# A change to a kernel

A Trainium2 kernel in raw Bass. Each change is traced through the code before it is run; then its result is given, and at the end why.

## The inputs

From the reference program:

~~~python
D_MODEL = 1024
BATCH = 1
SEQ = 1024
DEPTH = 1
D_MIX = D_MODEL
M_HEADS = 4
M_DH = 96
M_W = M_HEADS * M_DH
M_CHUNK = 64
M_CONV = 4
A_HEADS = 6
A_KV = 2
A_DH = 64
A_W = A_HEADS * A_DH
A_KVW = A_KV * A_DH
WINDOW = 128
S_HEADS = 4
S_DH = 64
S_W = S_HEADS * S_DH
S_BLOCK = 128
EPS = 1e-6
SPLITS = (M_W, M_W, M_HEADS, M_HEADS, M_W,
          A_W, A_KVW, A_KVW, A_W,
          S_W, S_W, S_W, S_W)
N_IN = int(sum(SPLITS))
OFFSETS = tuple(int(o) for o in np.cumsum(SPLITS)[:-1])
DEPTH_2 = 2
N_EVEN = (DEPTH_2 + 1) // 2
N_ODD = DEPTH_2 // 2
NSA_HEADS = 8
HEAD_DIM = 64
KV_GROUPS = 2
HEADS_PER_GROUP = NSA_HEADS // KV_GROUPS
N_BRANCH = 3
CMP_BLOCK = 32
CMP_STRIDE = 16
CMP_HIDDEN = 128
SEL_BLOCK = 64
SEL_TOPK = 8
WINDOW_2 = 512
Q_BLOCK = 128
FORCE_BONUS = 1e4
NEG = -1e30
POOL_WIDTH = D_MODEL // 2
POOL_WINDOWS = (2, 4, 8, 16)
POOL_GROUPS = len(POOL_WINDOWS)
POOL_GROUP_DIM = POOL_WIDTH // POOL_GROUPS
NSA_WIDTH = NSA_HEADS * HEAD_DIM
CONV_WIDTH = 31
def setup_inputs(seed=0):
    out = dict(first_inputs(seed))
    for name, value in second_inputs(seed + 1).items():
        if name != "x":
            out[name + "_2"] = value
    return out
def setup_inputs(seed=0):
    import zlib
    import numpy as np
    out = dict(_drawn_inputs(seed))
    spreads = {}
    factors = {'g_post': 2.948,
     'm_conv_b': 6.396,
     'm_b_i': 64.0,
     'm_norm_g': 4.623,
     'm_skip': 7.615,
     'a_sinks': 43.937,
     'cmp_pos_k_2': 29.645,
     'conv_b_pw1_2': 6.078,
     'conv_b_dw_2': 3.332,
     'conv_ln_b_2': 6.388,
     'conv_b_pw2_2': 3.951,
     'cmp_pos_v_2': 3.131}
    for name, (base, spread) in spreads.items():
        noise = np.random.default_rng([zlib.crc32(name.encode()), seed]).standard_normal(out[name].shape)
        drawn = base * np.exp(spread * noise) if base else spread * noise
        out[name] = __import__('jax').numpy.asarray(drawn.astype(out[name].dtype))
    for name, factor in factors.items():
        out[name] = (out[name] * factor).astype(out[name].dtype)
    return out
~~~

## The kernel

This version passes the check below. Parts that the changes do not touch are left out, as marked.

~~~python
import concourse.bass as bass
from concourse import mybir
from contextlib import ExitStack
F32 = mybir.dt.float32
F32R = mybir.dt.float32r
ALU = mybir.AluOpType
ACT = mybir.ActivationFunctionType
AX = mybir.AxisListType
P = 128
S = 1024
D = 1024
KC = D // P
TB = S // P
EPS = 1e-6
# ... lines 15 to 17 left out
M_H, M_D, M_CONV = 4, 96, 4
# ... lines 19 to 27 left out
VGW = M_W + 2 * M_H
# ... lines 29 to 36 left out
N_EVEN, N_ODD = 16, 15
# ... lines 38 to 43 left out
SLOT = KC * VGW
(V_C, V_BMOD, V_GPRE, V_GPOST, V_MIX, V_FFN, V_BPW1, V_BDW, V_LNG, V_LNB, V_BPW2) = (
    0, 8, 32, 40, 48, 64, 80, 96, 104, 112, 120)
V_WDW, V_FINAL = 128, 376
V_CW, V_CB, V_NG, V_SKIP, V_PS = 384, 400, 404, 408, 412
V_POS = 416
N_COLS = 448
# ... lines 51 to 54 left out
def build(nc, x, c, w_mod, b_mod, g_pre, g_post, w_in, m_conv_w, m_conv_b, m_wq, m_wk, m_b_i, m_b_f,
# ... lines 56 to 60 left out
    with ExitStack() as ctx:
# ... lines 62 to 64 left out
        def place(name, shape, offset, dtype=F32):
            size = 4
            for n in shape[1:]:
                size *= n
            assert offset + size <= ARENA, name
            return nc.alloc_sbuf_tensor_at(name, shape, dtype, offset=base + offset)
        def sem(name):
            return ctx.enter_context(nc.semaphore(name))
        A_RING = 4 * KC * S
        A_SC = A_RING + 4 * 2 * SLOT
        A_SMALL = A_SC + 4 * 4 * S
        A_MAIN = A_SMALL + 4352
        A_BIG = A_MAIN + 4 * KC * S
        A_DISTS = A_BIG + 4 * FC * S
        xt = place("xt", [P, KC, S], 0)
        qt = place("qt", [P, N_H, S], 0, F32R)
        ring = place("ring", [P, 2, SLOT], A_RING)
        ring_parts = place("ring_parts", [P, 2, SLOT], A_RING, F32R)
        sc = place("sc", [P, 4, S], A_SC)
        cols = place("cols", [P, N_COLS], A_SMALL)
        ident = place("ident", [P, P], A_SMALL + 1792)
        ones = place("ones", [P, P], A_SMALL + 2304)
        stat = place("stat", [P, 16, 4], A_SMALL + 2816)
        misc = place("misc", [P, 288], A_SMALL + 3072)
        ht = place("ht", [P, KC, S], A_MAIN)
# ... lines 90 to 107 left out
        PASSES = ((0, 0), (1, 0), (0, 1))
# ... lines 109 to 111 left out
        ps = ctx.enter_context(nc.psum_tensor("ps", [P, 4096], F32))
        def bank(b, n=1):
            return ps[:, 512 * b:512 * (b + n)]
        def part(a, shape=None, parts=P):
            n = 1
            for s_ in shape:
                n *= s_
            v = big[0:parts, a:a + n]
            if len(shape) == 2:
                return v.rearrange("p (a b) -> p a b", a=shape[0])
            if len(shape) == 3:
# ... lines 123 to 131 stand in the diff
        gated_parts = [place("gated_high", [P, 5, S], A_BIG + 4 * 9216, F32R), place("gated_low", [P, 5, S], A_BIG, F32R)]
        mz = part(5120, (M_H, S), M_D)
        mz_packed = part(5120, (3, S))
# ... lines 135 to 148 left out
        xr = place("xr", [P, KC, S], A_BIG + 4 * 14336)
        hin = [h_part[0], place("hin_low", [P, KC, S], A_BIG + 4 * 14336, F32R)]
        mvg_raw = part(0, (KC * VGW,))
        mvg = [place("mvg_high", [P, KC * VGW], A_BIG + 4 * KC * VGW, F32R)[:, :],
               place("mvg_low", [P, KC * VGW], A_BIG, F32R)[:, :]]
        cu = place("cu", [M_D, M_H, S], 0)
        mu = place("mu", [M_D, 2, S + 3], 4 * 4096)
# ... lines 156 to 225 left out
        s.par_in = sem("par_in")
# ... lines 227 to 230 left out
        s.tr_done = sem("tr_done")
        s.cols_ok = sem("cols_ok")
        s.c_act = sem("c_act")
        s.mod_done = sem("mod_done")
        s.x_put = sem("x_put")
        s.par_up = sem("par_up")
        s.mod_used = sem("mod_used")
        s.c_in = sem("c_in")
# ... lines 239 to 244 left out
        s.h_mul = sem("h_mul")
        s.h_hi = sem("h_hi")
        s.h_ok = sem("h_ok")
# ... lines 248 to 268 left out
        s.w_hi = sem("w_hi")
        s.w_split = sem("w_split")
# ... lines 271 to 279 left out
        s.g_out = sem("g_out")
# ... lines 281 to 309 left out
        s.mvg_in = sem("mvg_in")
        s.raw_in = sem("raw_in")
        s.big_hi = sem("big_hi")
        s.big_split = sem("big_split")
        s.d_done = sem("d_done")
        s.conv_done = sem("conv_done")
# ... lines 316 to 332 left out
        s.x_spilled = sem("x_spilled")
# ... lines 334 to 362 left out
        wide_in = [sem("wide_in%d" % i) for i in range(5)]
# ... lines 364 to 369 left out
        T_IN = len(tiles)
        T_MU, T_MZ, T_AZ, T_SZ, T_AQ, T_AK, T_SK, T_SQ = (T_IN + n for n in (0, 4, 8, 11, 13, 16, 17, 19))
# ... lines 372 to 390 left out
        def splits(t):
            return sum(SPLIT[0:t + 1])
        def freed(t):
            if t - 2 in (T_MIX + 6, T_MIX + 7):
                return s.u_split, A_UNITS + 3 * SETS
            if SPLIT[t - 2]:
# ... lines 397 to 403 stand in the diff
            return s.out_odd if t % 2 else s.out_even
        def raw_of(t):
            return ring[:, t % 2, 0:KC * P]
        def parts_of(t):
            return [ring_parts[:, t % 2, KC * P * (1 + p_):KC * P * (2 + p_)] for p_ in range(2)]
        def slot(t, parts=P):
            return ring[0:parts, t % 2, :]
# ... lines 411 to 415 left out
        def stage(eng, name):
            eng.drain().then_inc(s.stage_end, 1)
            eng.wait_ge(s.stage_end, 4 * (STAGES.index(name) + 1))
        J_IN = 0
# ... lines 420 to 515 left out
        N_PAR = 21
# ... lines 517 to 520 left out
        H_OK = {0: 0, 2: 8, 4: 16, 5: 24}
# ... lines 522 to 543 left out
        DOWN_PIECES = [(i, j, min(2, SETS - j)) for i in range(7) for j in range(0, SETS, 2) if i > 1 or j < SETS - 1]
# ... lines 545 to 554 left out
        def stored(l, set_):
            return 32 * ((SETS // 2 + (set_ % 2 == 0)) * l + set_ // 2 + 1)
        def f_slot(q):
# ... lines 558 to 564 stand in the diff
            return ring[:, n, 0:KC * GC] if n < 2 else late[:, n - 2, :]
        def f_split(l, q):
            return UNITS * l + unit_of(q // 2, "3" + "gu"[q % 2]) + 1
        def f_before(q):
            return max(n for n in range(q) if f_slot(n) == f_slot(q))
# ... lines 570 to 620 left out
        x_kept = nc.dram_tensor("x_kept", [P, KC, S], F32)[:, :, :]
        block = ctx.enter_context(nc.Block())
        @block.sync
        def _(sp):
            def load(dst, src, arrived):
                sp.dma_start(dst, src).then_inc(arrived, 16)
            load(misc[:, 8:16], c[0].rearrange("(p k) -> p k", p=P), s.c_in)
            for half in range(2):
# ... lines 629 to 642 stand in the diff
                w, at, pairs = tile_of(t, KC, sum(n for _, n in pieces)), 0, []
                for c0, n in pieces:
# ... lines 645 to 666 stand in the diff
            sp.wait_ge(s.ht_copied, 2 * M_H)
            av_v = av_raw.rearrange("p (k n) -> p k n", k=KC)
            load(av_v[:, :, 0:A_KVW], win_v[:, :, C_AK + A_KVW:C_AK + 2 * A_KVW], s.raw_in)
# ... lines 670 to 682 left out
            for i in range(KC):
                t = T_OUT + i
                tile(t, (tile_of(t, 5, P), w_out[0][M_W:D, P * i:P * i + P].rearrange("(k p) n -> p k n", p=P)))
                if i == 3:
                    sp.wait_ge(s.stage_end, 4 * (STAGES.index("attended") + 1))
# ... lines 688 to 691 left out
            for at, kind in enumerate(NIN_TILES):
# ... lines 693 to 702 left out
                if at == 1:
                    sp.wait_ge(s.g_out, J_OUT + 8)
                    for w1, src in zip(cmp_w1, (cmp_k_w1_2, cmp_v_w1_2)):
                        load(w1, src[0].rearrange("(i q) n -> q i n", q=P), s.raw_in)
                elif at == 2:
                    sp.wait_ge(s.raw_in, 64)
# ... lines 709 to 717 left out
            def ffn_tiles(l):
# ... lines 719 to 728 left out
                def hidden_rows(n):
                    i, j, count = DOWN_PIECES[n]
                    if n >= 2:
                        i_, j_, count_ = DOWN_PIECES[n - 2]
                        sp.wait_ge(s.x_split, B_UNITS * l + SETS * i_ + j_ + count_)
# ... lines 734 to 772 left out
                sp.wait_ge(rows_out[1], stored(l, SETS - 2))
                sp.wait_ge(s.u_split, f_split(l, 2 * SETS - 3))
# ... lines 775 to 795 left out
            for i in range(KC):
                t = T_PW2 + i
                if i < 2:
                    sp.wait_ge((s.gate_out, s.up_out)[i], N_PW + KC)
                tile(t, (tile_of(t, KC, P), p2_v[:, :, P * i:P * i + P]))
            ffn_tiles(1)
            for t in range(TB):
                sp.wait_ge(out_copied(t), t // 2 + 1)
                load(out[0].rearrange("(t p) d -> p t d", p=P)[:, t, :], ht[:, t, :], rows_out[t % 2])
            for j in range(2):
                sp.wait_ge(rows_out[j], stored(1, SETS - 1 - j) + 16 * TB // 2)
        @block.tensor
        def _(pe):
# ... lines 809 to 811 left out
            def group(j):
                if j >= 2:
                    pe.wait_ge(g_free[j % 2], j // 2)
                return bank(2 * (j % 2), 2)
            def feature_chunk(j, w, kk, src, m, norm=None, between=None):
                o = group(j)
                for half in range(2):
                    if half and between is not None:
                        between()
                    for k in range(kk):
                        if norm is not None and half == 0:
                            pe.wait_ge(s.h_ok, H_OK[norm] + k + 1)
                        last = mm(o[0:m, 512 * half:512 * half + 512], w(k), src(k)[:, 512 * half:512 * half + 512],
                                  start=k == 0, stop=k == kk - 1)
                last.then_inc(s.g_out, 1)
            def used():
                pe.drain().then_inc(s.w_used, 1)
            def spread(n):
                pe.wait_ge(s.rs_made, n + 1)
                o = 2048 if n == 2 else 3072
                for t in range(TB):
# ... lines 833 to 857 stand in the diff
                    last = mm(ps[:, 3072 + t:3073 + t], sc[:, 2, P * t:P * t + P], ones[:, 0:1], start=True, stop=True)
                last.then_inc(s.sum_done, 1)
# ... lines 860 to 870 stand in the diff
            hs = lambda k: ht[:, k, :]
            j = [J_IN]
            def wide(t, n, c0, m, count, norm=None):
                w = tile_of(t, KC, n)
                for i in range(count):
                    feature_chunk(j[0], lambda k: w[:, k, c0 + m * i:c0 + m * i + m], KC, hs, m,
                                  norm if i == 0 else None)
                    j[0] += 1
            def tokens(t, n, c0, m, per, stride):
                w = tile_of(t, KC, n)
                for i in range(TB // per):
# ... lines 882 to 886 left out
                    last.then_inc(s.g_out, 1)
                    j[0] += 1
            def gates_turned():
                pe.wait_ge(g_free[1], (J_IN + 5) // 2 + 1)
# ... lines 891 to 895 left out
            def rows_turned():
                pe.wait_ge(s.rows_acted, 2)
                pe.wait_ge(g_free[0], (J_IN + 6) // 2 + 1)
# ... lines 899 to 903 left out
            def split_of(t, width):
                hi, lo = (w[:, 0:KC * width].rearrange("p (k n) -> p k n", k=KC) for w in parts_of(t))
                return lambda p_, k: (hi, lo)[p_][:, k, :]
            def split_chunk(j_, t, m, norm=None, between=None):
                pe.wait_ge(s.w_split, splits(t))
                w, o = split_of(t, m), group(j_)
                order = [(half, k) for half in range(2) for k in range(KC)]
                if norm is not None:
                    order = [(half, k) for k in range(KC) for half in range(2)]
                for half, k in order:
                    if norm is not None and half == 0:
                        pe.wait_ge(s.h_ok, H_OK[norm] + k + 1)
                    if between is not None and half and k == 0:
                        between()
                    for p_, (wp_, rp_) in enumerate(PASSES):
                        last = mm(o[0:m, 512 * half:512 * half + 512], w(wp_, k), hin[rp_][:, k, 512 * half:512 * half + 512],
                                  start=k == 0 and p_ == 0, stop=k == KC - 1 and p_ == 2)
                last.then_inc(s.g_out, 1)
            def split_tokens(j_, pair, n, count, parts):
                pe.wait_ge(s.big_split, count)
                hi, lo = (w.rearrange("p (k n) -> p k n", k=KC) for w in pair)
                for i in range(TB // 2):
# ... lines 926 to 931 left out
                    last.then_inc(s.g_out, 1)
            def filled(n):
                f, k = n // 8, n % 8
                m, o, _ = filling(f)
                t = T_MZ + f // 2
                if k == 0:
                    if f % 2 == 0:
                        pe.wait_ge(s.w_split, splits(t))
# ... lines 940 to 955 left out
            def fill(count):
                for _ in range(count):
                    filled(fills[0])
                    fills[0] += 1
            def queries_keys(t):
# ... lines 961 to 972 left out
                last.then_inc(s.qk_done, 1)
                for h in range(M_H):
# ... lines 975 to 983 stand in the diff
            split_chunk(J_IN + 7, T_MU + 3, M_D)
            fill(16)
            rows_turned()
            fill(2)
# ... lines 988 to 999 left out
            for t in range(TB):
# ... lines 1001 to 1019 left out
                fill(FILLED(t) - fills[0])
                pe.wait_ge(s.ms_weighted, t + 1)
                for h in range(M_H):
# ... lines 1023 to 1029 stand in the diff
                if n >= 2:
                    pe.wait_ge(s.ht_copied, n - 1)
                for b in range(4):
                    last = pe.transpose(ps[0:M_D, 2048 + 512 * (n % 2) + P * b:2048 + 512 * (n % 2) + P * b + P],
                                        mv[:, 4 * half + b, h, 0:M_D], ident[:, :])
                last.then_inc(s.ht_done, 1)
                fill(2)
            fill(8 * FILLS - fills[0])
# ... lines 1038 to 1044 left out
            def first_parts(n):
# ... lines 1046 to 1049 left out
                if k == 0:
                    if f == 0:
                        pe.wait_ge(s.big_split, 5)
                    if f % 4 == 0:
                        pe.wait_ge(s.w_split, splits(t))
# ... lines 1055 to 1232 left out
            def piece_of(un, b):
                p_ = un.piece + b // 4
# ... lines 1235 to 1297 left out
            def split_passes(t, banks, ready=None, count=0, freeing=False):
                pe.wait_ge(s.w_split, splits(t))
                hi, lo = (w.rearrange("p (k n) -> p k n", k=KC) for w in parts_of(t))
# ... lines 1301 to 1456 left out
        def _(a):
            f = a.activation
            chained = [0]
            def chain(ins):
                chained[0] += 1
                ins.then_inc(s.act_chain, 1)
                a.wait_ge(s.act_chain, chained[0])
            def load(dst, src, arrived):
                a.dma_start(dst, src).then_inc(arrived, 16)
# ... lines 1466 to 1470 left out
            a.wait_ge(s.c_in, 16)
            f(misc[:, 8:16], misc[:, 8:16], ACT.Silu).then_inc(s.c_act, 1)
# ... lines 1473 to 1502 left out
            def root(n, eps=EPS):
                if n == 5:
                    a.wait_ge(s.ln_sum, KC // 2)
                else:
                    a.wait_ge(s.sum_done, n - (n > 5))
                f(root_sum, ps[:, 3072:3072 + TB], ACT.Sqrt, bias=eps, scale=1.0 / D).then_inc(s.rs_ready, 1)
            a.wait_ge(s.x_in, 32)
            for t in range(TB):
                last = f(xr[:, t, :] if t < 5 else sc[:, t - 5, :], big[:, D * t:D * t + D], ACT.Square, accum_out=x_square_sums[:, t:t + 1])
            chain(last)
            f(root_sum, x_square_sums, ACT.Sqrt, bias=EPS, scale=1.0 / D).then_inc(s.rs_ready, 1)
            for k in range(KC):
# ... lines 1515 to 1531 stand in the diff
                        a.wait_ge(s.g_rooted, 7 + j - J_NV)
                    else:
                        a.wait_ge(s.g_out, j + 1)
                    src = bank(2 * (j % 2), 2)[0:m, :]
                    for i, (o, func) in enumerate(zip(outs, funcs)):
                        piece = src
                        if per:
                            piece = src[:, 0:per * stride].rearrange("p (b n) -> p b n", b=per)
                            piece = piece[:, :, pieces[i][0]:pieces[i][1]]
                        if len(o.shape) == 4:
                            piece = piece.rearrange("p b (h d) -> p b h d", h=o.shape[2])
                        last = f(o, piece, func, scale=scale)
                    last.then_inc(g_free[j % 2], 1)
                    j += 1
                return j
            w8 = A_D ** -0.5
            cp = lambda o, fn=ACT.Copy, sc_=1.0, m=P: ([o], m, 0, 0, None, [fn], sc_)
            def silu(h):
                a.wait_ge(s.conv_done, h + 1)
                f(cu[:, h, :], cu[:, h, :], ACT.Silu, bias=cols[0:M_D, V_CB + h:V_CB + h + 1]).then_inc(s.cu_ok, 1)
            copied = [0]
            def fill_copies(upto):
                while copied[0] < upto // 8:
# ... lines 1555 to 1557 left out
                    f(z, bank(o)[0:m, :], ACT.Copy).then_inc(s.fill_free, 1)
                    copied[0] += 1
                    if n % 2:
# ... lines 1561 to 1572 stand in the diff
            a.wait_ge(s.rows_made, 1)
            chain(f(hr(2), hr(1), ACT.Abs))
            chain(f(hr(2), hr(2), ACT.Exp, scale=-1.0))
            f(hr(2), hr(2), ACT.Ln, bias=1.0).then_inc(s.rows_acted, 1)
            a.wait_ge(s.conv_done, 1)
            copy_out(J_IN + 6, [cp(mu[:, 0, 3:S + 3], m=M_D)])
            high(T_MZ, KC * M_D)
            a.wait_ge(s.conv_done, 2)
            copy_out(J_IN + 7, [cp(mu[:, 1, 3:S + 3], m=M_D)])
# ... lines 1582 to 1596 left out
            def queries_keys(t):
# ... lines 1598 to 1600 left out
                f(mq[:, t % 2, :], ps[0:M_D, 512:1024], ACT.Copy, scale=M_D ** -0.5).then_inc(s.qk_copied, 1)
# ... lines 1602 to 1622 left out
            f(mst[:, 3], mst[:, 2], ACT.Sqrt, bias=EPS, scale=1.0 / M_D).then_inc(s.ms_root, 1)
# ... lines 1624 to 1630 left out
            f(av_part[0], av_raw, ACT.Copy).then_inc(s.big_hi, 1)
# ... lines 1632 to 1638 left out
            a.wait_ge(s.big_split, 2)
            for k in range(3):
                f(mz_high[k], mz_packed[:, k, :], ACT.Copy).then_inc(s.big_hi, 1)
# ... lines 1642 to 1730 left out
            def hidden_values(kv):
# ... lines 1732 to 1734 left out
                for g in range(2):
                    f(hid[:, g, 0:N_CMP], ps[:, 2048 + N_CMP * g:2048 + N_CMP * g + N_CMP], ACT.Gelu_apprx_tanh,
                      bias=hbias[:, kv:kv + 1]).then_inc(s.cmp_hid, 1)
# ... lines 1738 to 1791 left out
            def n_copies(un):
                for m, (_, blocks) in enumerate(un.pieces):
                    t, p_ = un.turn + m, un.piece + m
# ... lines 1795 to 1821 left out
            for g in range(4):
                a.wait_ge(s.pool_mm, g + 1)
                f(h_part[0][:, 4 + g, :], ps[:, pool_at(g):pool_at(g) + 1024], ACT.Copy,
                  scale=cols[:, V_PS + g:V_PS + g + 1]).then_inc(s.m_hi, 1)
# ... lines 1826 to 1857 left out
            def product_squares(l, n, t0, j0, gain):
# ... lines 1859 to 1863 left out
                for k in range(KC):
# ... lines 1865 to 1873 left out
                    else:
                        f(x_ops[:, 5:7, 0, k - 4, :], xt[:, k, :].rearrange("p (h t) -> p h t", h=2), ACT.Copy,
                          scale=weight(k)).then_inc(s.p_hi, 1)
# ... lines 1877 to 1981 left out
            for c_, n in enumerate(PE_CONV):
# ... lines 1983 to 1989 left out
                for turn, parity in enumerate((1, 0)):
                    a.wait_ge(s.fold_out, 2 * c_ + turn + 1)
                    f(zc[:, n, parity, :], bank(4 * parity), ACT.Identity,
                      bias=cols[:, V_BDW + n:V_BDW + n + 1]).then_inc(s.zc_ok_pe, 1)
# ... lines 1994 to 2002 left out
            for k in range(KC):
                a.wait_ge(s.h_mul, H_MUL[5] + k + 1)
                shift, gain = cols[:, V_LNB + k:V_LNB + k + 1], cols[:, V_LNG + k:V_LNG + k + 1]
                f(planes(h_part[0][:, k, :]), zc[:, k], ACT.Silu, bias=shift, scale=gain)
                if k >= 2:
                    a.wait_ge(s.h_ok, H_OK[5] + k - 1)
                f(planes(sc[:, k % 2, :]), zc[:, k], ACT.Silu, bias=shift, scale=gain).then_inc(s.h_hi, 1)
            product_squares(1, 6, T_PW2, J_PW2, V_FFN + 8)
            a.wait_ge(s.rs_made, 8)
            for t in range(0, TB, 2):
                a.wait_ge(s.ft_done, t + 1)
                f(ht[:, t, :], bank(2 * (t % 3), 2), ACT.Copy, scale=root_col[:, t:t + 1]).then_inc(s.out_even, 1)
        @block.vector
        def _(v):
            tt, ts, stt = v.tensor_tensor, v.tensor_scalar, v.scalar_tensor_tensor
            mul, add, sub, mx = ALU.mult, ALU.add, ALU.subtract, ALU.max
            chained = [0]
            def chain(ins):
                chained[0] += 1
                ins.then_inc(s.dve_chain, 1)
                v.wait_ge(s.dve_chain, chained[0])
# ... lines 2024 to 2043 left out
            def root(n):
                v.wait_ge(s.rs_ready, n + 1)
                v.reciprocal(root_col, root_sum).then_inc(s.rs_made, 1)
                if 0 < n < 7:
                    v.wait_ge(s.rs_wide, n + 1)
            def weighed(k):
                v.wait_ge(*mod_arrived(k))
                if k == 0:
                    v.wait_ge(s.c_act, 1)
                    ts(mod_sum, mod_at[k], misc[:, 8:9], None, mul).then_inc(s.mod_used, 1)
# ... lines 2054 to 2077 stand in the diff
            v.wait_ge(s.mod_done, 2)
            chain(tt(misc[:, 16:32], ps[:, 512:528], cols[:, V_BMOD:V_BMOD + 16], add))
# ... lines 2080 to 2086 stand in the diff
                    if k < KC:
                        if k >= 2:
                            v.wait_ge(s.h_ok, H_OK[norm] + k - 1)
                        stt(sc[:, k % 2, :], xt[:, k, :], cols[:, gain + k:gain + k + 1], bank(6, 2), mul, mul)\
                            .then_inc(s.h_mul, 1)
                    if k >= 1:
                        v.wait_ge(s.h_hi, H_HI[norm] + k)
# ... lines 2094 to 2116 stand in the diff
                    low(T_MZ + lowered[0], KC * (M_D if lowered[0] < M_H else P))
                    lowered[0] += 1
            def convolved(h):
                jm = J_IN + (0, 1, 6, 7)[h]
                v.wait_ge(g_free[jm % 2], jm // 2 + 1)
                w = lambda t: cols[0:M_D, V_CW + 4 * t + h:V_CW + 4 * t + h + 1]
                chain(ts(cu[:, h, :], mu[:, h % 2, 0:S], w(0), None, mul))
                for t in range(1, M_CONV):
                    ins = stt(cu[:, h, :], mu[:, h % 2, t:t + S], w(t), cu[:, h, :], mul, add)
                    if t < M_CONV - 1:
                        chain(ins)
                ins.then_inc(s.conv_done, 1)
# ... lines 2129 to 2141 left out
            ts(hr(1), ps[0:4, 3072:4096], misc[0:4, 1:2], None, add).then_inc(s.rows_made, 1)
# ... lines 2143 to 2179 left out
            for t in range(TB):
# ... lines 2181 to 2187 left out
                for h in range(M_H):
                    stt(ct[:, h, :], ct[:, h, :], car[0:M_D, h, t:t + 1], ps[0:M_D, 3072 + 97 * h:3169 + 97 * h], mul, add)
                v.wait_ge(s.mintra, t + 1)
                for h in range(M_H):
                    last = stt(mv[:, t, h, :], ps[:, 2048 + 97 * h:2145 + 97 * h], rc[:, t, 32 + h:33 + h],
                               intra[:, h, :], mul, add)
                last.then_inc(s.mstate, 1)
            hn = mv.rearrange("p t h d -> p (t h) d")
            m0, m1, m2, m3 = (mst[:, i] for i in range(4))
# ... lines 2197 to 2202 stand in the diff
            chain(tt(hn[:, :, 0:M_D], hn[:, :, 0:M_D], over(f1), mul))
            chain(tt(sqs, hn[:, :, 0:M_D], hn[:, :, 0:M_D], mul))
            v.tensor_reduce(f2, sqs, AX.X, add).then_inc(s.ms_sum, 1)
# ... lines 2206 to 2225 left out
            v.wait_ge(s.big_hi, 2)
            tt(av_part[1], av_raw, av_part[0].bitcast(F32), sub).then_inc(s.big_split, 1)
            for i in range(6):
                low(T_AQ + 2 + i)
                if i == 3:
                    for k in range(3):
                        v.wait_ge(s.big_hi, 3 + k)
                        tt(mz_low[:, k, :], mz_packed[:, k, :], mz_high[k].bitcast(F32), sub).then_inc(s.big_split, 1)
# ... lines 2234 to 2241 left out
            def divided(n):
# ... lines 2243 to 2245 left out
                for m in (n, n + 1):
                    row = weights_row(m)
                    ts(row, row, stat[:, m % 16, 2:3], None, mul).then_inc(s.e_done, 1)
# ... lines 2249 to 2448 left out
            def n_biases(un):
# ... lines 2450 to 2459 left out
                else:
                    if un.row >= 4:
                        before = nsa_soft[un.row - 4]
# ... lines 2463 to 2650 left out
            def add_product(t0, j0, put_one, norm, l, gain):
                weight = lambda k: cols[:, gain + k:gain + k + 1]
                def part_low(op, q, scale=None):
                    raw, hi, lo = x_raw[op][:, q, :], x_ops[:, op, 0, q, :].bitcast(F32), x_ops[:, op, 1, q, :]
# ... lines 2655 to 2879 left out
            pair = cols[:, V_WDW:V_WDW + 16 * N_ODD].rearrange("p (m two n) -> p m two n", two=2, n=KC)
# ... lines 2881 to 2949 left out
            def squares_added(p_):
                v.wait_ge(s.sq_ready, 8 * 4 + 2 * p_ + 2)
                if p_ >= 2:
                    v.wait_ge(s.ln_sum, p_ - 1)
                tt(sc[:, 2 + p_ % 2, :], sc[:, 0, :], sc[:, 1, :], add).then_inc(s.sq_used, 2)
            for k in range(KC):
                stt(zc[:, k], planes(bank(2, 2)), -1.0 / D, zc[:, k], mul, add).then_inc(s.xc_done, 1)
# ... lines 2957 to 2962 left out
            for k in range(KC + 1):
                if k < KC:
                    tt(zc[:, k], zc[:, k], planes(bank(6, 2)), mul).then_inc(s.h_mul, 1)
                if k >= 1:
                    v.wait_ge(s.h_hi, H_HI[5] + k)
                    tt(h_part[1][:, k - 1, :], sc[:, (k - 1) % 2, :], h_part[0][:, k - 1, :].bitcast(F32), sub)\
                        .then_inc(s.h_ok, 1)
# ... lines 2970 to 2976 left out
            for t in range(1, TB, 2):
                v.wait_ge(s.ft_done, t + 1)
                ts(ht[:, t, :], bank(2 * (t % 3), 2), root_col[:, t:t + 1], None, mul).then_inc(s.out_odd, 1)
        @block.gpsimd
        def _(g):
            chained = [0]
            def chain(ins):
                chained[0] += 1
                ins.then_inc(s.pool_chain, 1)
                g.wait_ge(s.pool_chain, chained[0])
# ... lines 2987 to 2992 left out
            select(ident[:, :], [[-1, P]], ALU.not_equal, 1.0, 0, 1).then_inc(s.const_ok, 1)
            dist = ht[:, 0, 0:256]
            chain(g.iota(dist, [[-1, 256]], base=P, channel_multiplier=1, allow_small_or_imprecise_dtypes=True))
            for h in range(A_H):
                o = swa_bias[:, 256 * h:256 * h + 256]
                chain(g.tensor_scalar(o, dist, -a_slope(h), 0.0, ALU.mult, ALU.add))
# ... lines 2999 to 3002 left out
            g.memset(selr, 0.0)
            chain(g.memset(ct, 0.0))
            for h in range(M_H):
# ... lines 3006 to 3011 stand in the diff
                g.wait_ge(s.l_done, n + 1)
                for row, fill in ((keep[:, n % 2, :], 1.0), (weights_row(n), 0.0)):
                    last = select(row[:, un.w - P:un.w], [[-1, P]], ALU.is_gt, fill, 0, 1)
                last.then_inc(s.z_masked, 1)
            stage(g, "attended")
# ... lines 3017 to 3058 left out
            pooled(*U_ORDER[3], flat_ht[:, 0:S + 16], None).then_inc(s.pool_d, 1)
# ... lines 3060 to 3085 left out
~~~

## The check

Each version is built for the chip and then run in the instruction-level simulator with its race detector on. The run must end, and the outputs must be finite and agree with the reference within bounds. A version can fail by a data race, a semaphore race, a deadlock, NaN or inf, wrong values, a read of memory that it has not written, or a refusal by the build. The simulator fills memory that was never written with NaN and refuses most reads of bytes that still belong to an earlier tile. The race detector takes semaphore waits and drains, with what follows from them, as order. Queue order serves between TensorE's matmuls and transposes, except in the row-tile case below; on another engine it does not order a compute instruction's write after an earlier compute instruction's read, whatever the distance. It also counts as data races, when nothing orders them, two engines on one PSUM bank and 32-partition quadrant, reads included; two matmuls from different row tiles of one tiling mode into one bank and quadrant; and two Pool instructions in which different Q7 cores both read or both write the same 16 partitions, the cores being counted from each operand's start partition. A wait on an engine's compute instruction covers its earlier compute instructions. Most reads of SBUF or PSUM bytes last written under another tensor's name are refused, padding included.

## Change 1, to the kernel above

~~~diff
--- before.py
+++ after.py
@@ -123,9 +123,13 @@
                 return v.rearrange("p (a b c) -> p a b c", a=shape[0], b=shape[1])
             return v
         flat_ht = ht[:, :, :].rearrange("p a b -> p (a b)")
-        mod_at = [ring[:, 0, 0:3 * D], ring[:, 1, 0:3 * D], flat_ht[:, 4096:4096 + 3 * D], part(19456, (3 * D,)),
-                  ring[:, 0, 0:3 * D], ring[:, 1, 0:3 * D], flat_ht[:, 4096:4096 + 3 * D], part(3136, (3 * D,))]
-        mod_sum = ht[:, 1:4, :].rearrange("p a b -> p (a b)")
+        flat_ring = ring[:, :, :].rearrange("p a b -> p (a b)")
+        mod_at = [flat_ring[:, 2 * D * i:2 * D * i + 2 * D] for i in range(3)]
+        mod_at += [flat_ht[:, 4 * D:6 * D], flat_ht[:, 6 * D:8 * D], part(19456, (2 * D,)), flat_ht[:, 4 * D:6 * D],
+                   flat_ht[:, 6 * D:8 * D]]
+        mod_sum = flat_ht[:, D:3 * D]
+        gate_raw = place("gate_raw", [P, D], 16384)[:, :]
+        gate_sum = place("gate_sum", [P, D], 16384 + 4 * D)[:, :]
         az = part(0, (3, S))
         sz = part(3072, (2, S))
         gated_raw = part(0, (5, S))
@@ -397,7 +401,9 @@
                 return s.w_split, splits(t - 2)
             return s.w_used, t - 1 - splits(t - 2)
         def mod_arrived(k):
-            return (wide_in[4], 16) if k == 7 else (wide_in[k % 4], 16 * (k // 4 + 1))
+            if k == 5:
+                return s.mvg_in, 16
+            return (wide_in[k], 16) if k < 5 else (wide_in[k - 6], 32)
         def pool_at(g):
             return 1024 * ((J_MIX + 1) % 2) if g == 2 else 2048 + 1024 * (g % 2)
         def out_copied(t):
@@ -558,7 +564,7 @@
             return q % 4
         def f_arrived(l, q):
             every = [f_slot(n) for n in range(2 * SETS)]
-            before = mod_arrived(f_slot(q) + (4 if f_slot(q) < 3 else 0))[1]
+            before = mod_arrived(f_slot(q) + (6 if f_slot(q) < 2 else 0))[1]
             return before + 16 * (l * every.count(f_slot(q)) + every[0:q + 1].count(f_slot(q)))
         def f_raw(q):
             n = f_slot(q)
@@ -629,14 +635,20 @@
                 load(big[:, 4096 * half:4096 * half + 4096].rearrange("p (t d) -> p t d", d=D),
                      x[0].rearrange("(t p) d -> p t d", p=P)[:, 4 * half:4 * half + 4, :], s.x_in)
             def load_mod(k):
-                load(mod_at[k], w_mod[0].rearrange("(p k) n -> p k n", p=P)[:, k, :], mod_arrived(k)[0])
-            for k in range(4):
+                load(mod_at[k], w_mod[0].rearrange("(p k) n -> p k n", p=P)[:, k, 0:2 * D], mod_arrived(k)[0])
+            for k in range(6):
                 load_mod(k)
+            def load_gate(k):
+                if k:
+                    sp.wait_ge(s.mod_used, KC + k)
+                else:
+                    sp.wait_ge(s.conv_done, M_H)
+                load(gate_raw, w_mod[0].rearrange("(p k) n -> p k n", p=P)[:, k, 2 * D:3 * D], s.c_in)
             def tile(t, *pairs):
                 if t >= 2:
                     sp.wait_ge(*freed(t))
                 else:
-                    sp.wait_ge(s.mod_used, 5 + t)
+                    sp.wait_ge(s.mod_used, 3)
                 for dst, src in pairs:
                     load(dst, src, w_ready[t % 2])
             def joined(t, src, pieces):
@@ -645,22 +657,27 @@
                     pairs.append((w[:, :, at:at + n], src[:, :, c0:c0 + n]))
                     at += n
                 tile(t, *pairs)
-            for k in range(4, 7):
-                sp.wait_ge(s.mod_used, k - 3)
+            for k in range(6, KC):
+                sp.wait_ge(s.mod_used, k - 2)
                 load_mod(k)
-            sp.wait_ge(s.tr_done, KC)
-            load_mod(7)
             for h in range(2):
                 joined(T_MU + h, win_v, ((C_MU + M_D * h, M_D),))
+            sp.wait_ge(s.tr_done, KC)
+            sp.wait_ge(s.mod_used, 6)
             load(mvg_raw.rearrange("p (k n) -> p k n", k=KC), win_v[:, :, C_MVG:C_MVG + VGW], s.mvg_in)
             load(qk[:, 0], m_wq[0].rearrange("h d e -> d h e"), s.qk_in)
             load(qk[:, 1], m_wk[0].rearrange("h d e -> d h e"), s.qk_in)
             for h in range(2, M_H):
                 joined(T_MU + h, win_v, ((C_MU + M_D * h, M_D),))
             for h in range(M_H):
+                if h == 3:
+                    load_gate(0)
                 joined(T_MZ + h, win_v, ((C_MZ + M_D * h, M_D),))
             for i in range(3):
+                load_gate(2 * i + 1)
+                load_gate(2 * i + 2)
                 joined(T_AZ + i, win_v, ((C_AZ + P * i, P),))
+            load_gate(7)
             for i in range(2):
                 joined(T_SZ + i, win_v, ((C_SZ + P * i, P),))
             joined(T_AQ, win_v, ((C_AQ, A_D), (C_AQ + 3 * A_D, A_D)))
@@ -833,25 +850,27 @@
                     last = mm(ps[:, o + P * t:o + P * t + P], root_col[:, t:t + 1].to_broadcast([P, P]), ident[:, :],
                               start=True, stop=True)
                 last.then_inc(s.rs_wide, 1)
+            def idle_products(count):
+                for _ in range(count):
+                    mm(ps[:, 2560:2560 + N_COLS], ones[:, :], cols[:, :], start=True, stop=True)
             pe.wait_ge(s.const_ok, 2)
             pe.wait_ge(s.x_in, 32)
             for k in range(KC):
                 b = 2 + 2 * (k % 2)
                 if k >= 2:
                     pe.wait_ge(s.x_put, k - 1)
-                if k == 2:
-                    pe.wait_ge(s.par_in, 16 * N_PAR)
-                    for i, (n, o) in enumerate(((128, 0), (128, 128), (128, 256), (32, V_CW), (32, V_POS))):
-                        last = pe.transpose(ps[:, o:o + n], sc[0:n, 3, P * i:P * i + P], ident[0:n, 0:n])
-                    last.then_inc(s.par_up, 1)
-                    spread(0)
                 for t in range(TB):
                     last = pe.transpose(ps[:, 512 * b + P * t:512 * b + P * t + P],
                                         big[:, D * t + P * k:D * t + P * k + P], ident[:, :])
                 last.then_inc(s.tr_done, 1)
-            def idle_products(count):
-                for _ in range(count):
-                    mm(ps[:, 2560:2560 + N_COLS], ones[:, :], cols[:, :], start=True, stop=True)
+            pe.wait_ge(s.par_in, 16 * N_PAR)
+            for i, (n, o) in enumerate(((128, 0), (128, 128), (128, 256), (32, V_CW), (32, V_POS))):
+                last = pe.transpose(ps[:, o:o + n], sc[0:n, 3, P * i:P * i + P], ident[0:n, 0:n])
+            last.then_inc(s.par_up, 1)
+            spread(0)
+            pe.wait_ge(s.cols_ok, 1)
+            pe.wait_ge(s.x_put, KC)
+            idle_products(5)
             def column_sums(n):
                 pe.wait_ge(s.sq_used, 8 * n if n > 1 else 15)
                 for t in range(TB):
@@ -860,11 +879,9 @@
             def norm_sum(n):
                 column_sums(n)
                 spread(n)
-            pe.wait_ge(s.x_put, KC)
             pe.wait_ge(s.mod_used, KC)
-            for n in range(24):
-                o = 512 + n if n < 16 else 2560 + n
-                last = mm(ps[:, o:o + 1], mod_sum[:, P * n:P * n + P], ones[:, 0:1], start=True, stop=True)
+            for n in range(16):
+                last = mm(ps[:, 512 + n:513 + n], mod_sum[:, P * n:P * n + P], ones[:, 0:1], start=True, stop=True)
                 if n % 8 == 7:
                     last.then_inc(s.mod_done, 1)
             stage(pe, "loaded")
@@ -975,9 +992,27 @@
                     last = mm(ps[:, 1536 + M_D * h:1536 + M_D * h + M_D], cu[:, h, P * t:P * t + P], qk[:, 1, h, :],
                               start=True, stop=True)
                 last.then_inc(s.ktok_done, 1)
+            def first_chunks():
+                pair = [(group(J_IN + i), split_of(T_MU + i, M_D)) for i in range(2)]
+                for k in range(KC):
+                    pe.wait_ge(s.h_ok, H_OK[0] + k + 1)
+                    for i, (o, w) in enumerate(pair):
+                        if k == 0:
+                            pe.wait_ge(s.w_split, splits(T_MU + i))
+                        for half in range(2):
+                            for p_, (wp_, rp_) in enumerate(PASSES):
+                                last = mm(o[0:M_D, 512 * half:512 * half + 512], w(wp_, k),
+                                          hin[rp_][:, k, 512 * half:512 * half + 512],
+                                          start=k == 0 and p_ == 0, stop=k == KC - 1 and p_ == 2)
+                        if k == KC - 1:
+                            last.then_inc(s.g_out, 1)
+            def gate_sums():
+                pe.wait_ge(s.mod_used, 2 * KC)
+                for n in range(KC):
+                    last = mm(ps[:, 1536 + n:1537 + n], gate_sum[:, P * n:P * n + P], ones[:, 0:1], start=True, stop=True)
+                last.then_inc(s.mod_done, 1)
             fills = [0]
-            split_chunk(J_IN, T_MU, M_D, norm=0)
-            split_chunk(J_IN + 1, T_MU + 1, M_D)
+            first_chunks()
             hin_parts = [[h_[:, k, :] for k in range(KC)] for h_ in hin]
             split_tokens(J_IN + 2, mvg, VGW, 1, hin_parts)
             split_chunk(J_IN + 6, T_MU + 2, M_D, between=gates_turned)
@@ -1023,7 +1058,9 @@
                     last = mm(ps[:, 2560 + 97 * h:2560 + 97 * h + 97], weigh[:, t, h, :], mv[:, t, h, :],
                               start=True, stop=True)
                 last.then_inc(s.mo_done, 1)
-            fill(28)
+            fill(4)
+            gate_sums()
+            fill(24)
             pe.wait_ge(s.ht_ready, 1)
             for n in range(2 * M_H):
                 h, half = n // 2, n % 2
@@ -1515,17 +1552,17 @@
                 b = 2 + 2 * (k % 2)
                 a.wait_ge(s.tr_done, k + 1)
                 f(xt[:, k, :], bank(b, 2), ACT.Copy).then_inc(s.x_put, 1)
-            stage(a, "loaded")
-            a.dma_start(x_kept, xt[:, :, :]).then_inc(s.x_spilled, 16)
             def high(t, n=KC * P):
                 a.wait_ge(w_ready[t % 2], arrives[t])
                 f(parts_of(t)[0][:, 0:n], raw_of(t)[:, 0:n], ACT.Copy).then_inc(s.w_hi, 1)
-            high(T_MU, KC * M_D)
+            for i in range(2):
+                high(T_MU + i, KC * M_D)
+            stage(a, "loaded")
+            a.dma_start(x_kept, xt[:, :, :]).then_inc(s.x_spilled, 16)
             for k in range(KC):
                 a.wait_ge(s.h_mul, k + 1)
-                f(hin[0][:, k, :], xr[:, k, :], ACT.Copy).then_inc(s.h_hi, 1)
-                if k == 3:
-                    high(T_MU + 1, KC * M_D)
+                f(hin[0][:, k, :], xr[:, k, :], ACT.Identity, bias=misc[:, 16 + k:17 + k],
+                  scale=misc[:, 40 + k:41 + k] if k < 2 else 1.0).then_inc(s.h_hi, 1)
             def copy_out(j, jobs):
                 for outs, m, per, stride, pieces, funcs, scale in jobs:
                     if j >= J_NV:
@@ -1561,12 +1598,12 @@
                         t = T_MZ + n // 2 + 2
                         high(t, KC * (M_D if t < T_AZ else P))
             hr = lambda i: gate_rows[i]
+            a.wait_ge(s.mvg_in, 32)
+            f(mvg[0], mvg_raw, ACT.Copy).then_inc(s.big_hi, 1)
             a.wait_ge(s.x_spilled, 16)
             copy_out(J_IN, [cp(mu[:, 0, 3:S + 3], m=M_D)])
-            a.wait_ge(s.mvg_in, 16)
-            f(mvg[0], mvg_raw, ACT.Copy).then_inc(s.big_hi, 1)
+            copy_out(J_IN + 1, [cp(mu[:, 1, 3:S + 3], m=M_D)])
             high(T_MU + 2, KC * M_D)
-            copy_out(J_IN + 1, [cp(mu[:, 1, 3:S + 3], m=M_D)])
             high(T_MU + 3, KC * M_D)
             copy_out(J_IN + 2, [([mv[:, 2 * i:2 * i + 2, :, 0:M_D], gi[:, 2 * i:2 * i + 2, :]], P, 2, 512,
                                  [(0, M_W), (M_W, VGW)], [ACT.Copy] * 2, 1.0) for i in range(4)])
@@ -2054,24 +2091,22 @@
                 else:
                     v.wait_ge(s.mod_used, k)
                     stt(mod_sum, mod_at[k], misc[:, 8 + k:9 + k], mod_sum, mul, add).then_inc(s.mod_used, 1)
-            def rooted(k):
-                v.wait_ge(s.x_put, k + 1)
-                tt(xr[:, k, :], xt[:, k, :], bank(6, 2), mul)
-            weighed(0)
-            v.wait_ge(s.par_up, 1)
-            v.tensor_copy(cols[:, :], ps[:, 0:N_COLS]).then_inc(s.cols_ok, 1)
-            weighed(1)
-            root(0)
-            weighed(2)
-            weighed(3)
+            def low(t, n=KC * P):
+                v.wait_ge(s.w_hi, splits(t))
+                hi, lo = parts_of(t)
+                tt(lo[:, 0:n], raw_of(t)[:, 0:n], hi[:, 0:n].bitcast(F32), sub).then_inc(s.w_split, 1)
+            for k in range(KC):
+                weighed(k)
+                if k == 4:
+                    root(0)
+                elif k == 6:
+                    v.wait_ge(s.par_up, 1)
+                    v.tensor_copy(cols[:, :], ps[:, 0:N_COLS]).then_inc(s.cols_ok, 1)
             v.wait_ge(s.rs_wide, 1)
-            rooted(0)
-            for k in range(1, 4):
-                weighed(k + 3)
-                rooted(k)
-            weighed(7)
-            for k in range(4, KC):
-                rooted(k)
+            for k in range(2):
+                tt(xr[:, k, :], xt[:, k, :], bank(6, 2), mul).then_inc(s.h_mul, 1)
+            for i in range(2):
+                low(T_MU + i, KC * M_D)
             v.wait_ge(s.cols_ok, 1)
             v.wait_ge(s.small_in, 96)
             v.tensor_scalar(misc[:, 56:62], misc[:, 2:8], -1.0, None, mul)
@@ -2080,7 +2115,7 @@
             stt(misc[:, 40:48], misc[:, 24:32], 1.0, cols[:, V_GPRE:V_GPRE + 8], add, mul)
             def gate_columns():
                 v.wait_ge(s.mod_done, 3)
-                chain(tt(misc[:, 32:40], ps[:, 2576:2584], cols[:, V_BMOD + 16:V_BMOD + 24], add))
+                chain(tt(misc[:, 32:40], ps[:, 1536:1544], cols[:, V_BMOD + 16:V_BMOD + 24], add))
                 tt(misc[:, 48:56], misc[:, 32:40], cols[:, V_GPOST:V_GPOST + 8], mul)
             def normed(norm, gain, lows):
                 for k in range(KC + 1):
@@ -2094,23 +2129,21 @@
                         tt(lows[k - 1], sc[:, (k - 1) % 2, :], h_part[0][:, k - 1, :].bitcast(F32), sub)\
                             .then_inc(s.h_ok, 1)
             stage(v, "loaded")
-            def low(t, n=KC * P):
-                v.wait_ge(s.w_hi, splits(t))
-                hi, lo = parts_of(t)
-                tt(lo[:, 0:n], raw_of(t)[:, 0:n], hi[:, 0:n].bitcast(F32), sub).then_inc(s.w_split, 1)
-            low(T_MU, KC * M_D)
-            for k in range(KC + 1):
+            for k in range(2):
+                chain(ts(sc[:, k, :], xr[:, k, :], misc[:, 40 + k:41 + k], misc[:, 16 + k:17 + k], mul, add))
+                v.wait_ge(s.h_hi, k + 1)
+                tt(hin[1][:, k, :], sc[:, k, :], hin[0][:, k, :].bitcast(F32), sub).then_inc(s.h_ok, 1)
+            for k in range(2, KC + 1):
                 if k < KC:
-                    ts(xr[:, k, :], xr[:, k, :], misc[:, 40 + k:41 + k], misc[:, 16 + k:17 + k], mul, add).then_inc(s.h_mul, 1)
-                if k >= 1:
+                    stt(xr[:, k, :], xt[:, k, :], misc[:, 40 + k:41 + k], bank(6, 2), mul, mul).then_inc(s.h_mul, 1)
+                if k >= 3:
                     v.wait_ge(s.h_hi, k)
-                    tt(hin[1][:, k - 1, :], xr[:, k - 1, :], hin[0][:, k - 1, :].bitcast(F32), sub).then_inc(s.h_ok, 1)
-            low(T_MU + 1, KC * M_D)
-            gate_columns()
+                    stt(hin[1][:, k - 1, :], xr[:, k - 1, :], misc[:, 15 + k:16 + k], hin[0][:, k - 1, :].bitcast(F32),
+                        add, sub).then_inc(s.h_ok, 1)
+            v.wait_ge(s.big_hi, 1)
+            tt(mvg[1], mvg_raw, mvg[0].bitcast(F32), sub).then_inc(s.big_split, 1)
             v.wait_ge(s.x_spilled, 16)
             chain(v.memset(mu[:, :, 0:3], 0.0))
-            v.wait_ge(s.big_hi, 1)
-            tt(mvg[1], mvg_raw, mvg[0].bitcast(F32), sub).then_inc(s.big_split, 1)
             lowered = [2]
             def fill_lows(upto):
                 while 16 * (lowered[0] - 1) <= upto and lowered[0] < FILLS // 2 + 2:
@@ -2197,6 +2230,7 @@
             f0, f1, f2, f3 = (m.rearrange("p t h -> p (t h)") for m in (m0, m1, m2, m3))
             over = lambda m: m.unsqueeze(2).to_broadcast([P, TB * M_H, M_D])
             v.wait_ge(s.mstate, TB)
+            gate_columns()
             chain(stt(f0, hn[:, :, M_D], -1.0, hn[:, :, M_D], mul, mx))
             chain(tt(m0, m0, rc[:, :, 64:68], mx))
             chain(v.reciprocal(f1, f0))
@@ -3006,6 +3040,14 @@
                 chain(select(selr[:, h, :], [[0, P]], ALU.not_equal, 1.0, -h, 1))
             chain(g.memset(mv[:, :, :, M_D], 1.0))
             stage(g, "loaded")
+            for k in range(KC):
+                g.wait_ge(s.c_in, 16 * (k + 2))
+                if k == 0:
+                    g.tensor_scalar(gate_sum, gate_raw, misc[:, 8:9], 1.0, ALU.mult, ALU.mult).then_inc(s.mod_used, 1)
+                else:
+                    chain(g.tensor_scalar(gate_raw, gate_raw, misc[:, 8 + k:9 + k], 1.0, ALU.mult, ALU.mult))
+                    g.wait_ge(s.mod_used, KC + k)
+                    g.tensor_tensor(gate_sum, gate_sum, gate_raw, ALU.add).then_inc(s.mod_used, 1)
             stage(g, "attention_in")
             for i, un in enumerate(stick_units):
                 n = N_SWA + i
~~~

### Trace

1. The diff, in order.
 - `mod_at` becomes eight 2048-float pieces: three in the ring, 4D:6D and 6D:8D of `flat_ht` (each used twice), and one in `big`. `mod_sum` shrinks to 2D. `gate_raw` and `gate_sum` appear at bytes 16384 and 20480.
 - `mod_arrived` and `f_arrived` are renumbered. `mvg_in` serves piece 5.
 - SP loads 2D columns per piece, adds `load_gate` on `c_in`, and changes the waits before the first tiles and `mvg`.
 - PE moves the parameter transposes after the x transposes, adds five idle products in bank 5, keeps 16 column sums, and gains `first_chunks` and `gate_sums` (bank 3).
 - ACT and DVE reorder the first norm, `high`, `low` and `mvg`. `gate_columns` moves behind `mstate`. Pool sums the gate.

2. Spaces. VGW = 392, so SLOT = 3136 and the ring has 6272 floats; the three pieces end at 6144. `flat_ht` ends at 8192. Piece 5 spans 19456:21504, inside the old 19456:22528. New territory in `ht` is row 7. Could Pool constants sit there before "loaded"? The only printed Pool use of `ht` before "loaded" is `dist` in row 0. The placements are left out, so no collision is shown.

3. Reload counts. SP loads pieces 0..5 freely. Piece 6 waits `mod_used` 4, so piece 3 has been read; piece 7 waits 5, so piece 4 has been read. They raise `wide_in[0]` and `wide_in[1]` to 32, after DVE passed the 16 waits. `wide_in[2]`, `[3]` and `[4]` end at 16. `f_arrived` gives 32, 32, 16, 16 for slots 0..3: `mod_arrived(6)`, `(7)`, `(2)`, `(3)`. This agrees.

4. `mvg_in` carries piece 5 and then the mvg weights. Could the second DMA meet DVE's wait for 16? SP waits `mod_used` 6, which follows `weighed(5)`. ACT waits for 32. Is `big[0:3136]` still read by ACT's Square or by PE? `tr_done` 8 follows all transposes, and the later ones waited for `x_put`, which ACT raised after the squares. Closed.

5. First tiles: pieces 0, 1 and 2 fill the ring. The wait `mod_used, 3` covers both slots, including piece 1, which straddles them. ACT's two `high` calls and DVE's two `low` calls before "loaded" need only those loads. SP waits for `tr_done` after them, so there is no cycle.

6. Startup on DVE and PE. DVE does `weighed(4)`, then `root(0)`, which needs `rs_ready` 1 from ACT. At k = 6 it waits `par_up`, raised by PE after its transposes. PE's `spread(0)` needs `rs_made` 1, already issued at k = 4. DVE then waits `rs_wide`. PE waits `cols_ok`, then `x_put` 8, and writes bank 5, whose last reader was ACT's copy. The order is acyclic. The removed `x_put` waits on DVE: `rs_wide` 1 follows PE's wait for `x_put` 6, so `xt[0]` and `xt[1]` are present; the other rows are read after "loaded".

7. Norm. For k = 0, 1, `xr` holds x·r, ACT makes gain·xr+bias, DVE makes the same in `sc`, waits `h_hi` k+1 and subtracts. For k = 2 DVE writes x·gain·r and ACT adds misc 18. At k = 3 DVE adds `misc[:, 18:19]`, which is index 15+3, and subtracts high part 2. At k = 8 it takes index 23 and row 7. `h_mul` totals 2+6 = 8 and `h_ok` 2+6 = 8, so later offsets hold. `hin[1]` overwrites `xr` in place only after `h_hi`, hence after ACT's read. A fused rounding on ACT against two on DVE is a last-bit difference.

8. `xt` is now read in this loop, while `mu` and `cu` overlay it. ACT's first `mu` write follows g_out 1, hence h_ok 8, hence every DVE read. DVE's `memset` of `mu` follows its own reads of rows 4 and 5 through h_mul, ACT and h_hi. `x_spilled` is awaited on both. Closed by semaphores, not queue order.

9. `first_chunks`: groups 0 and 1 are banks 0-1 and 2-3. Four accumulations are open in four different banks, so no start clears another's bits; the Trainium skill's "PSUM" page makes the zero region one bank. `start` holds at k = 0, pass 0. g_out rises once per chunk. ACT copies both chunks out before `high(T_MU + 2)` and `high(T_MU + 3)`, so PE has finished with both part slots. The earlier `mvg` split waits `mvg_in` 32 and nothing from PE.

10. Gate bytes: 16384..24575 lie inside `mu` (16384..24599). Gate 0 waits `conv_done` 4, after every convolution read; ACT's `mu` writes preceded those. DMA writes `gate_raw`, and Pool reads it under that name. k = 0: `c_in` 32, write `gate_sum`, `mod_used` 9; the next load waits 9. k = 4: `c_in` 96, scale, wait own 12, add, 13; load 5 waits 13. k = 7: `c_in` 144, total 16. One DMA at a time on `c_in`, so no partial count mixes. Pool's in-place scale is chained before the add, and the operands are SBUF only. The activated c values came before "loaded".

11. Could Pool's increments meet DVE's `mod_used` waits? Pool starts after "loaded", where PE has waited for 8, and its first data follows SP's earlier waits. No mixing.

12. Deadlock through SP: PE in `gate_sums` waits `mod_used` 16, so load 7, which stands after T_AZ+2; that needs `w_split` for T_AZ, hence fill 48 copied and `fill_lows` reached on DVE. Has this happened before DVE stops in `gate_columns`? `FILLED`, `FILLS` and the loop calls on ACT and DVE are left out. After the loop at least 4+24+16 fills are issued inside 8·FILLS. With FILLS = 18 (four mz, three az and two sz tiles, two halves each), up to 100 may be done by the loop's end, which would suffice. Nothing printed shows a cycle.

13. Bank 3: `gate_sums` writes 1536:1544 where `ktok` lived. The last `ktok` reader precedes the final weighting that PE waits for, as far as printed. DVE reads it after `mod_done` 3, now raised once by `gate_sums`, following 2 from n = 7 and 15. The next tensors there come after `ht_ready`, which the norm behind `gate_columns` should feed.

14. Weighing: no fault follows from the printed lines. The riskiest new access is the gate DMA into `mu`, closed by `sp.wait_ge(s.conv_done, M_H)` and `sp.wait_ge(s.mod_used, KC + k)`. Remaining doubt is a hidden overlay there and the fill count of step 12. The forecast is a pass.

Verdict before the run: it passes the check (chance of passing: 77 in 100).

### Result

The version passed the check. It also gave the right result on a Trainium2 chip.

## Why change 1 passed

A near version failed with a data race:

~~~text
PsumBankConflict: PSUM bank conflict (core 0): PE WRITE(ps) and the earlier Activation READ(ps) both use PSUM bank 5, partitions 0-31, and nothing orders them: the earlier instruction is Activation instruction #45 and engine PE is only synchronized with Activation instructions through #43.
Prior Instruction I-16589 : ACT Activation wait:S[tr_done]>=8 out=[dt.float32@xt_49_set+7168:[[8192, 128], [1, 1024]]] in=[dt.float32@ps_set+2048:[[4096, 128], [1, 1024]], 0, 1, 0] func=ActivationFunctionType.Copy  update:S[x_put]++1
[cut]
~~~

From that version to this one:

~~~diff
--- before.py
+++ after.py
@@ -870,4 +870,5 @@
             spread(0)
             pe.wait_ge(s.cols_ok, 1)
+            pe.wait_ge(s.x_put, KC)
             idle_products(5)
             def column_sums(n):
~~~

The easiest place to break is the warm-up added ahead of the column sums. The copy for k = 7 uses `b = 2 + 2 * (k % 2)` = 4, so ACT reads banks 4 and 5. `idle_products` writes `ps[:, 2560:2560 + N_COLS]`, columns 2560 to 3007, all in bank 5.

In the loop of x transposes, PE's last wait on ACT's copies is `x_put` 6, at k = 7. `pe.wait_ge(s.cols_ok, 1)` adds nothing about the last two: DVE's column copy waits for `par_up` from PE, and its earlier `root(0)` waits only for ACT's root, which precedes the copies. `pe.wait_ge(s.x_put, KC)` before `idle_products(5)` covers all eight.

The near version lacks that line there. Its message names ACT instruction #45 reading `ps_set+2048` into `xt_49_set+7168`, which is row 7, while PE is synchronized only through #43, the k = 5 copy that raises `x_put` to 6. The rule, from the checker and the Trainium skill's page "PSUM — Partial Sum Buffer", is that two engines on one bank and quadrant need an order, reads included. That page says such overlaps raise an error and spoil reads; the near version on the chip is not run.

The gate loads into old `mu` bytes are ordered by `conv_done`, then by `mod_used` and `c_in`.

The trace in hindsight. The forecast was right. Step 6 decided it: it listed the wait for `x_put` 8 and named ACT's copy as the last reader of bank 5. It did not spell out that `cols_ok` leaves the k = 6 and k = 7 copies uncovered, and step 14 ranked the gate DMA as riskier. Steps 2, 12 and 13 leaned on left-out lines, and step 12 took FILLS = 18 as a guess; the pass settles in the simulator that no hidden overlay of row 7, no cycle through load 7 and no clash in bank 3 is met. The right result on the chip is a separate run.

To carry over. When filler matmuls are placed ahead of existing work, find the last access to their PSUM bank, read or write, on every other engine and check that a wait before them covers that very access; a wait on a different engine's later work may not include it.
